# A change to a kernel

A Trainium2 kernel in raw Bass. Each change is traced through the code before it is run; then its result is given, and at the end why.

## The inputs

From the reference program:

~~~python
D_MODEL = 1024
BATCH = 1
SEQ = 256
DEPTH = 2
GRID_W = 64
P_DIM = 256
EPS = 1e-6
A_HEADS = 4
A_DK = 128
A_DV = 128
A_KDIM = A_HEADS * A_DK
A_WIDTH = A_HEADS * A_DV
A_CHUNK = 64
B_HEADS = 8
B_HEADDIM = 64
B_WIDTH = B_HEADS * B_HEADDIM
B_GROUPS = 2
B_STATE = 128
B_CONV = 5
B_CONV_DIM = B_WIDTH + 2 * B_GROUPS * B_STATE
B_CHUNK = 128
C_HEADS = 16
C_HEADDIM = 64
C_WIDTH = C_HEADS * C_HEADDIM
NA_ROWS = 8
NA_COLS = 16
NA_COL_BLOCK = 16
NA_KEY_COLS = 32
D_FF = 2816
N_EXPERTS = 8
TOP_K = 2
D_FF_EXPERT = 3584
N_EVEN = (DEPTH + 1) // 2
N_ODD = DEPTH // 2
EVEN_SPLITS = (A_KDIM, A_KDIM, A_KDIM, A_WIDTH, A_WIDTH, B_WIDTH, B_CONV_DIM, B_HEADS, B_HEADS)
EVEN_IN = sum(EVEN_SPLITS)
kernel_name = 'hybrid_hgrn2_ssd_natten_moe_encoder'
~~~

The reference program's inputs, by name, type and shape:

~~~text
x: float32 [1, 256, 1024]
p: float32 [2, 1, 256, 256]
hgrn_lb_raw: float32 [3, 512]
e_norm_mix_pre: float32 [1, 1024]
e_w_in: float32 [1, 1024, 4112]
e_conv_w: float32 [1, 5, 1024]
e_conv_b: float32 [1, 1024]
e_A_log: float32 [1, 2, 8]
e_dt_bias: float32 [1, 2, 8]
e_D: float32 [1, 8]
e_a_norm: float32 [1, 128]
e_b_norm: float32 [1, 512]
e_w_out: float32 [1, 1024, 1024]
e_norm_mix_post: float32 [1, 1024]
e_norm_ffn_pre: float32 [1, 1024]
e_w_ffn_gate: float32 [1, 1024, 2816]
e_w_ffn_up: float32 [1, 1024, 2816]
e_w_ffn_down: float32 [1, 2816, 1024]
e_norm_ffn_post: float32 [1, 1024]
o_norm_mix_pre: float32 [1, 1024]
o_w_qkv: float32 [1, 1024, 3072]
o_rpb: float32 [1, 16, 15, 31]
o_w_out: float32 [1, 1024, 1024]
o_norm_mix_post: float32 [1, 1024]
o_norm_ffn_pre: float32 [1, 1024]
o_w_router: float32 [1, 1024, 8]
o_w_exp_gate: float32 [1, 8, 1024, 3584]
o_w_exp_up: float32 [1, 8, 1024, 3584]
o_w_exp_down: float32 [1, 8, 3584, 1024]
o_norm_ffn_post: float32 [1, 1024]
ple_norm_in: float32 [2, 1024]
ple_w_gate: float32 [2, 1024, 1024]
ple_w_proj: float32 [2, 256, 1024]
ple_norm_post: float32 [2, 1024]
~~~

## The kernel

This version passes the check below. Parts that the changes do not touch are left out, as marked.

~~~python
from contextlib import ExitStack
import concourse.bass as bass
import numpy as np
from concourse import mybir
P = 128
SEQ = 256
NT = SEQ // P
D = 1024
KT = D // P
GRID_W = 64
EPS = 1e-6
A_HEADS, A_DK = 4, 128
B_HEADS, B_HD, B_GROUPS, B_CONV = 8, 64, 2, 5
C_HEADS, C_HD = 16, 64
# ... lines 15 to 19 left out
WIN = 3 * RPB_W + GRID_W
P_DIM = 256
H = 512
UNIT = 2048
RAW, SPLIT = 6, 3
FF_STEP = 256
# ... lines 26 to 36 left out
U_WIN = 0
U_WOUT0 = U_WIN + 16
U_FFN = U_WOUT0 + 4
U_PLE0 = U_FFN + 3 * FF_STEPS
U_QKV = U_PLE0 + 5
U_WOUT1 = U_QKV + 12
U_MOE = U_WOUT1 + 4
U_STEP = U_MOE + 4 - RAW
U_TAIL = U_MOE + 4
# ... lines 46 to 72 left out
def trunk(nc, a, out):
    ctx = ExitStack()
    with ctx:
# ... lines 76 to 78 left out
        hi = [sb(f"hi{i}", [P, UNIT], F32R) for i in range(SPLIT)]
        lo = [sb(f"lo{i}", [P, UNIT], F32R) for i in range(SPLIT)]
# ... lines 81 to 219 left out
        S = {}
        for n in (
# ... lines 222 to 225 left out
                "hF_turned hT_hi_done hT_lo_done hi_ready ident_ready inverse_a items_ready job_evac job_exp "
# ... lines 227 to 242 left out
        def used(eng, u, turns=None):
            eng.wait_ge(S["unit_used"], unit_count(u + 1, turns))
# ... lines 245 to 251 left out
        rev = nc.dram_tensor("rpb_reversed", (C_HEADS, RPB_H), F32, kind="Internal").ap()
        @block.sync
        def _(sp):
            def load(u, src, k, turns=None):
                if u >= RAW:
                    sp.wait_ge(S["lo_ready"], unit_count(u - RAW + 1, turns))
                sp.dma_start(views(raw[u % RAW], k), src).then_inc(raw_in[u % RAW], 16)
# ... lines 259 to 282 left out
            for hf in range(2):
                for c in range(2):
                    load(U_WOUT0 + 2 * hf + c, rows(e_w_out, 4 * hf, 4, c * H, H), 4)
            for m, w in enumerate((w_g, w_u)):
                load(U_FFN + m, rows(w, 0, KT, 0, FF_STEP), KT)
            with sp.Fori(0, (FF_STEPS - 1) // 2) as it:
                for b in range(2):
                    for m, w in enumerate((w_g, w_u)):
                        src = w[:, bass.ds(it * (2 * FF_STEP) + (b + 1) * FF_STEP, FF_STEP)].rearrange("(k p) n -> p k n", p=P)
                        load(U_FFN + 2 + 3 * b + m, src, KT, it)
                    src = w_d[bass.ds(it * (2 * FF_STEP) + b * FF_STEP, FF_STEP), :].rearrange("(k p) n -> p k n", p=P)
                    load(U_FFN + 2 + 3 * b + 2, src, 2, it)
# ... lines 295 to 302 left out
            square(o_w_out, U_WOUT1, 2)
            def gu(e, f, u, turns):
                for m, name in enumerate(("o_w_exp_gate", "o_w_exp_up")):
                    w = a[name][0]
                    for hf in range(2):
                        src = w[bass.ds(e, 1), hf * H:(hf + 1) * H, bass.ds(f * H, H)] \
                            .rearrange("e (k p) n -> p (e k) n", p=P)
                        load(u + 2 * m + hf, src, 4, turns)
            def dn(e, f, u, turns):
                w = a["o_w_exp_down"][0]
                for hf in range(2):
                    src = w[bass.ds(e, 1), bass.ds(f * H + hf * 256, 256), :] \
                        .rearrange("e (k p) n -> p (e k) n", p=P)
                    load(u + hf, src, 2, turns)
            def item(e, turns):
                gu(e, 0, U_MOE, turns)
                with sp.Fori(1, FE_STEPS) as f:
                    gu(e, f, U_MOE + 4 - RAW, turns + f)
                    dn(e, f - 1, U_MOE + 8 - RAW, turns + f)
                dn(e, FE_STEPS - 1, U_MOE + 4, turns + (FE_STEPS - 1))
# ... lines 323 to 329 left out
            ple(U_MOE, 1, n_items * FE_STEPS)
# ... lines 331 to 336 left out
        def _(pool):
# ... lines 338 to 345 left out
            def bcast(dst, src, n, s):
                pool.dma_start(dst, src.partition_broadcast(P)).then_inc(S[s], 16)
# ... lines 348 to 454 left out
            for r in range(SEQ // GRID_W):
                src = bass.AP(tensor=rev.tensor,
                              offset=RPB_H - 1 - (NA_ROWS - 1 - r) * RPB_W - (NA_COLS - 1) - (WIN - 1),
                              ap=[[1, GRID_W], [RPB_H, C_HEADS], [1, WIN]])
                pool.dma_start(win[(r % 2) * GRID_W:(r % 2 + 1) * GRID_W, r // 2, :, :], src).then_inc(S["win_in"], 16)
# ... lines 460 to 464 left out
            for t in range(NT):
                for h in range(C_HEADS):
                    base_ap = win[:, t, h, :]
                    src = bass.AP(tensor=base_ap.tensor, offset=base_ap.offset + WIN - 1,
                                  ap=[list(base_ap.ap[0]), [-RPB_W, 4], [-1, GRID_W]])
                    ins = pool.tensor_copy(bias[:, h, t, :].rearrange("p (r c) -> p r c", c=GRID_W), src)
# ... lines 471 to 490 left out
                      allow_small_or_imprecise_dtypes=True).then_inc(S["moe_consts"], 1)
            pool.memset(acc[:, :, :], 0.0).then_inc(S["moe_consts"], 1)
            pool.memset(y_hi[:, :].bitcast(F32), 0.0).then_inc(S["moe_init"], 1)
            pool.memset(y_lo[:, :].bitcast(F32), 0.0).then_inc(S["moe_init"], 1)
            pool.memset(selT[:, :].bitcast(F32), 0.0).then_inc(S["moe_init"], 1)
            load_gain(6)
            pool.wait_ge(S["xgh_done"], 1)
            pool.tensor_tensor(xg_lo[:, :, :], xn[:, :, :], xg_hi[:, :, :].bitcast(F32), ALU.subtract).then_inc(S["xgl_done"], 1)
        @block.scalar
        def _(act):
            steps = [0]
            A = act.activation
            def link(ins):
                steps[0] += 1
                ins.then_inc(S["act_step"], 1)
                act.wait_ge(S["act_step"], steps[0])
            def round_hi(u, turns=None):
                act.wait_ge(raw_in[u % RAW], 16 * (u // RAW + 1) if turns is None else turns * 16 + 16 * (u // RAW + 1))
                if u >= SPLIT:
                    act.wait_ge(S["unit_used"], unit_count(u - SPLIT + 1, turns))
                A(hi[u % SPLIT][:, :], raw[u % RAW][:, :], ACT.Copy).then_inc(S["hi_ready"], 1)
# ... lines 512 to 517 stand in the diff
                act.wait_ge(S["sq_done"], 4 * r + 4)
                act.wait_ge(S["eps_added"], r + 1)
                for t in range(NT):
                    ins = A(root[:, t:t + 1], sums[:, 2 + t:3 + t], ACT.Sqrt, bias=sums_e[:, t:t + 1])
                ins.then_inc(S["root_done"], 1)
# ... lines 523 to 530 stand in the diff
                    for b in range(2):
                        kt = 2 * j + b
                        sc_ = 1.0 if gain is None else vcol[:, gain + kt:gain + kt + 1]
                        ins = A(hT_hi[:, kt, :], turn_bank(m, j)[:, b * SEQ:(b + 1) * SEQ], ACT.Copy, scale=sc_)
                    ins.then_inc(S["hT_hi_done"], 1)
            act.wait_ge(S["consts"], 1)
            roots(0, lambda t, hf: x[:, t, hf * H:(hf + 1) * H], lambda k: act.wait_ge(S["x_in"], 16 * NT),
                  lambda t, hf: vgz[:, hf, t, :])
            round_hi(0)
            act.wait_ge(S["vcol_ready"], 1)
            turned(0, V_GAIN["mix0"])
            act.wait_ge(S["ident_ready"], 1)
            A(ident_r[:, :], ident[:, 0:16], ACT.Copy)
            act.wait_ge(S["wdt_in"], 16)
            A(wdt_hi[:, :, :], wdt[:, :, :], ACT.Copy).then_inc(S["wdt_hi_done"], 1)
            def evac_group(c):
                name = WIN_GROUPS[c][0]
                used(act, U_WIN + 2 * c + 1)
                for b in range(2):
                    bank = B[2 * (c % 2) + b]
                    if name in ("ff", "fb"):
                        g = G[0] if name == "ff" else G[1]
# ... lines 553 to 584 left out
            def ahead(end, turns=None):
                while nxt[0] < end:
                    round_hi(nxt[0], turns)
                    nxt[0] += 1
            for c in range(9):
                ahead(min(U_WIN + 2 * c + SPLIT, U_WOUT0))
# ... lines 591 to 626 left out
            def group_squares(g):
                for t in range(NT):
                    act.wait_ge(S["second_gated" if g else "first_gated"], t + 1)
                    k = 8 + 2 * t + g
                    ins = A(squ[:, t, g * 256:(g + 1) * 256], xn[:, t, H + g * 256:H + (g + 1) * 256], ACT.Square,
                            accum_out=nrm[:, k:k + 1])
                return ins
            for h in range(B_HEADS):
                act.wait_ge(S["rbc_used"], h + 1)
                A(Lb[h % 2][:, 0:768], Lb[h % 2][:, 0:768], ACT.Exp).then_inc(S["l_exp"], 1)
                if 1 <= h <= 3:
                    ahead(U_WOUT0 + h)
                if h == 4:
                    turned(1, None, (0, 1))
                if h == 5:
                    act.wait_ge(S["y_pe"], 4)
                    for t in range(NT):
                        A(xn[:, t, H:H + 256], Y_BANKS[0][t][:, 0:256], ACT.Copy).then_inc(S["y_copied"], 1)
                if h == 7:
                    group_squares(0)
            A(root[:, NT:], ones[:, 0:1], ACT.Sqrt)
            link(group_squares(1))
# ... lines 649 to 659 stand in the diff
                used(act, U_FFN + 1 if c == 0 else U_FFN + 3 * c, loop)
                for j in range(2):
                    ins = A(ffs[:, j, :], B[2 * b + j][:, 0:SEQ], ACT.Silu)
                ins.then_inc(S["ff_silu"], 1)
                act.wait_ge(S["ff_mul"], k(c + 1))
                A(ffh[b][:, :, :], ffs[:, :, :], ACT.Copy).then_inc(S["ff_hi"], 1)
            ff_evac(0, 0)
            with act.Fori(0, (FF_STEPS - 1) // 2) as it:
                for b in range(2):
                    for m in range(3):
                        round_hi(U_FFN + 3 + 3 * b + m, it)
                    ff_evac(1 + b, (1 + b) % 2, it)
            def p_turned_hi(n):
                act.wait_ge(S["p_turned"], n + 1)
                A(pT_hi[n][:, :, :], P_BANK[n][:, :].rearrange("p (k t) -> p k t", k=2), ACT.Copy).then_inc(S["pT_hi_done"], 1)
            nxt[0] = U_PLE0
            p_turned_hi(0)
            ahead(U_PLE0 + SPLIT)
            def bank_y(t, hf):
                return B[4 + 2 * t + hf][:, :]
            post(1, bank_y, lambda k: act.wait_ge(S["ff_quarter"], k + 1) if k < 3 else used(act, U_PLE0 - 1))
            norm(2)
            turned(3, V_GAIN["ple0"])
            def ple(n, u0, turns=None):
                ahead(u0 + 5, turns)
                for k, (t, hf) in enumerate(QUARTERS):
                    used(act, u0 + 2 + 2 * hf, turns)
                    A(gate[n][:, t, hf * H:(hf + 1) * H], GATE_BANKS[n][k][:, :], ACT.Sigmoid).then_inc(S["sig_done"], 1)
                    if k == 1 and n == 0:
                        ahead(U_QKV + 1)
                post(2 if n == 0 else 5, lambda t, hf: gate[n][:, t, hf * H:(hf + 1) * H],
# ... lines 691 to 693 left out
            ahead(U_QKV + SPLIT)
            turned(4, V_GAIN["mix1"])
            def qkv_evac(c):
                used(act, U_QKV + 2 * c + 1)
# ... lines 698 to 701 left out
                        k0 = 4 * (c % 2) + 2 * b
                        ins = A(dst[:, k0:k0 + 2, :], bank[:, :].rearrange("p (k t) -> p k t", k=2), ACT.Copy)
                    else:
                        ins = A(vc[:, b, (c - 4) * H:(c - 3) * H], bank[:, :], ACT.Copy)
                ins.then_inc(S["qkv_evac"], 1)
            for c in range(6):
                ahead(U_QKV + 2 * c + 2 + SPLIT)
                qkv_evac(c)
            for i in range(C_HEADS + 1):
                if i < C_HEADS:
                    act.wait_ge(S["nm_done"], i + 1)
                    if i >= 2:
                        act.wait_ge(S["pt_done"], i - 1)
                    for t in range(NT):
                        ins = A(pr[i % 2][:, t, :], sc[i % 2][:, t, :], ACT.Exp, bias=nmax[:, i, t:t + 1],
                                accum_out=den[:, t, i:i + 1])
                        ins.then_inc(S["e_done"], 1)
                if i:
                    h = i - 1
                    act.wait_ge(S["pt_done"], h + 1)
                    if h >= 2:
                        act.wait_ge(S["oc_done"], h - 1)
# ... lines 724 to 730 stand in the diff
                act.wait_ge(S["hF_turned"], j + 1)
                A(hF[:, 2 * j:2 * j + 2, :], B[6 + j % 2][:, :].rearrange("p (k t) -> p k t", k=2),
                  ACT.Copy).then_inc(S["hF_copied"], 1)
            act.wait_ge(S["xg_ready"], 4)
            A(xg_hi[:, :, :], xn[:, :, :], ACT.Copy).then_inc(S["xgh_done"], 1)
            act.wait_ge(S["top_done"], 1)
            A(r1[:, 1, :, 0:1], r1[:, 0, :, 0:1], ACT.Exp).then_inc(S["top_exp"], 1)
            def gather_evac(k):
                act.wait_ge(S["gath_done"], k)
                for b in range(2):
                    ins = A(he_hi[:, 4 * b:4 * b + 4, :], B[5 + b][:, :].rearrange("p (k s) -> p k s", k=4), ACT.Copy)
                ins.then_inc(S["geh"], 1)
            def silu(u, turns):
                used(act, u + 1, turns)
                A(es[:, :], B[0][:, :], ACT.Silu).then_inc(S["esilu"], 1)
            def turned_hi(u):
                act.wait_ge(S["eturned"], u)
                A(eT_hi[:, :, :], B[4][:, :].rearrange("p (k s) -> p k s", k=4), ACT.Copy).then_inc(S["ehi"], 1)
            def y_high(i):
                used(act, U_MOE - 1, i * FE_STEPS)
                act.wait_ge(S["comb_done"], i + 1)
                act.wait_ge(S["selT_copied"], i + 1)
# ... lines 753 to 759 left out
            with act.Fori(0, n_items) as i:
                turns = i * FE_STEPS
                round_hi(U_MOE + 1, turns)
                round_hi(U_MOE + 2, turns)
                y_high(i)
                round_hi(U_MOE + 3, turns)
                round_hi(U_MOE + 4, turns)
                silu(U_MOE, turns)
# ... lines 768 to 782 left out
            nxt[0] = U_MOE + 1
            ahead(U_MOE + SPLIT, all_turns)
            post(4, lambda t, hf: acc[:, t, hf * H:(hf + 1) * H], lambda k: act.wait_ge(S["moe_acc"], k + 1))
            norm(5)
            turned(6, V_GAIN["ple1"])
            ple(1, U_MOE, all_turns)
        @block.vector
        def _(dve):
# ... lines 791 to 798 left out
            def take_lo(u, turns=None):
                dve.wait_ge(S["hi_ready"], unit_count(u + 1, turns))
                TT(lo[u % SPLIT][:, :], raw[u % RAW][:, :], hi[u % SPLIT][:, :].bitcast(F32),
                   ALU.subtract).then_inc(S["lo_ready"], 1)
            nxt = [0]
            def ahead(end, turns=None):
                while nxt[0] < end:
                    take_lo(nxt[0], turns)
                    nxt[0] += 1
            def inverse_roots(r):
                dve.wait_ge(S["root_done"], r + 1)
                link(dve.reciprocal(rstd[:, :], root[:, 0:NT]))
            def add_eps(r):
                dve.wait_ge(S["sq_done"], 4 * r + 2)
                TS(sums_e[:, :], sums[:, 0:2], EPS, None, ALU.add).then_inc(S["eps_added"], 1)
            def norm(n):
                add_eps(2 * n)
                inverse_roots(2 * n)
                for t in range(NT):
                    ins = TS(diags[n][:, t, :], ident[:, :], rstd[:, t:t + 1], None, ALU.mult)
                ins.then_inc(S["diag_ready"], 1)
            def turned(m, gain=None, js=range(4)):
                for j in js:
                    dve.wait_ge(S["hT_hi_done"], 4 * m + j + 1)
                    for b in range(2):
                        kt = 2 * j + b
                        src, top = turn_bank(m, j)[:, b * SEQ:(b + 1) * SEQ], hT_hi[:, kt, :].bitcast(F32)
                        if gain is None:
                            ins = TT(hT_lo[:, kt, :], src, top, ALU.subtract)
# ... lines 828 to 834 stand in the diff
                    cols = slice(hf * H, (hf + 1) * H)
                    dve.wait_ge(S["sq_done"], 4 * r + k + 1)
# ... lines 837 to 842 stand in the diff
                    STT(x[:, t, cols], xn[:, t, cols], rstd[:, t:t + 1], x[:, t, cols],
                        ALU.mult, ALU.add).then_inc(S["x_ready"], 1)
            dve.wait_ge(S["vcol_t"], 1)
            dve.tensor_copy(vcol[:, :], B[7][:, 0:V_N]).then_inc(S["vcol_ready"], 1)
            dve.wait_ge(S["vcol_ready"], 1)
            raw3 = vcol[:, V_LB:V_LB + 12].rearrange("p (l h) -> p l h", l=3)
            link(TT(lbt[:, 6, :], raw3[:, 0, :], raw3[:, 1, :], ALU.max))
            link(TT(lbt[:, 7, :], lbt[:, 6, :], raw3[:, 2, :], ALU.max))
            for l in range(3):
                ins = TT(lbt[:, l, :], raw3[:, l, :], lbt[:, 7, :], ALU.subtract)
            ins.then_inc(S["gates_done"], 1)
            norm(0)
            ahead(1)
            turned(0, V_GAIN["mix0"])
            dve.wait_ge(S["wdt_hi_done"], 1)
            TT(wdt_lo[:, :, :], wdt[:, :, :], wdt_hi[:, :, :].bitcast(F32), ALU.subtract).then_inc(S["wdt_lo_done"], 1)
            def lower_bounds():
                dve.wait_ge(S["logs_done"], 1)
                link(TT(lbt[:, 6, :], lbt[:, 3, :], lbt[:, 4, :], ALU.add))
                link(TT(lbt[:, 6, :], lbt[:, 6, :], lbt[:, 5, :], ALU.add))
                link(dve.reciprocal(lbt[:, 7, :], lbt[:, 6, :]))
# ... lines 864 to 955 left out
            def conv(b):
                dve.wait_ge(S["win_evac"], 4 + 2 * b)
                made = [0] * 4
                for j in range(B_CONV):
                    for i in range(4):
                        ct = 4 * b + i
                        src, dst = cin[:, i, j:j + SEQ], cout[:, ct, :]
                        w = vcol[:, V_CW + 8 * j + ct:V_CW + 8 * j + ct + 1]
                        if j == 0:
                            ins = TS(dst, src, w, vcol[:, V_CB + ct:V_CB + ct + 1], ALU.mult, ALU.add)
                        else:
                            dve.wait_ge(S["dve_step"], made[i])
                            ins = STT(dst, src, w, dst, ALU.mult, ALU.add)
# ... lines 969 to 972 left out
            for c in range(9):
                ahead(min(U_WIN + 2 * c + SPLIT, U_WOUT0))
# ... lines 975 to 1043 left out
            for h in range(B_HEADS + 1):
# ... lines 1045 to 1047 left out
                    scores(h - 1)
                if 2 <= h <= 4:
                    ahead(U_WOUT0 + h - 1)
                if h == 5:
                    turned(1, None, (0, 1))
            dve.wait_ge(S["y_pe"], B_HEADS)
            dve.wait_ge(S["dxs_done"], 2)
            ob = [xn[:, t, H + 256:D] for t in range(NT)]
            for t in range(NT):
                n = mark(TT(ob[t], Y_BANKS[1][t][:, 0:256], tmpn[:, t, 256:], ALU.add))
            dve.wait_ge(S["dve_step"], n)
            for t in range(NT):
                TT(ob[t], ob[t], vgz[:, 2, t, 256:], ALU.mult).then_inc(S["second_gated"], 1)
            dve.wait_ge(S["root_b"], 1)
            dve.wait_ge(S["bnb_in"], 16)
            link(dve.reciprocal(nrm[:, 8:12], nrm[:, 8:12]))
            for g in range(B_GROUPS):
                for t in range(NT):
                    c = slice(g * 256, (g + 1) * 256)
                    k = 8 + 2 * t + g
                    v = xn[:, t, H + g * 256:H + (g + 1) * 256]
                    ins = STT(v, v, nrm[:, k:k + 1], bnb[:, c], ALU.mult, ALU.mult)
# ... lines 1070 to 1080 stand in the diff
                dve.wait_ge(S["ff_silu"], k(c + 1))
                for j in range(2):
                    ins = TT(ffs[:, j, :], ffs[:, j, :], B[2 * b + j][:, SEQ:], ALU.mult)
                ins.then_inc(S["ff_mul"], 1)
                dve.wait_ge(S["ff_hi"], k(c + 1))
                TT(ffl[b][:, :, :], ffs[:, :, :], ffh[b][:, :, :].bitcast(F32), ALU.subtract).then_inc(S["ff_lo"], 1)
            ff_evac(0, 0)
            with dve.Fori(0, (FF_STEPS - 1) // 2) as it:
                for b in range(2):
                    for m in range(3):
                        take_lo(U_FFN + 3 + 3 * b + m, it)
                    ff_evac(1 + b, (1 + b) % 2, it)
            def p_turned_lo(n):
                dve.wait_ge(S["pT_hi_done"], n + 1)
                TT(pT_lo[n][:, :, :], P_BANK[n][:, :].rearrange("p (k t) -> p k t", k=2), pT_hi[n][:, :, :].bitcast(F32),
                   ALU.subtract).then_inc(S["pT_lo_done"], 1)
            nxt[0] = U_PLE0
            p_turned_lo(0)
            ahead(U_PLE0 + SPLIT)
            def bank_y(t, hf):
                return B[4 + 2 * t + hf][:, :]
            post(1, bank_y)
            norm(2)
            turned(3, V_GAIN["ple0"])
            def ple(n, u0, turns=None):
                ahead(u0 + 5, turns)
                for k, (t, hf) in enumerate(QUARTERS):
# ... lines 1108 to 1110 left out
                    if k == 1 and n == 0:
                        ahead(U_QKV + 1)
                post(2 if n == 0 else 5, lambda t, hf: gate[n][:, t, hf * H:(hf + 1) * H])
            ple(0, U_PLE0)
            norm(3)
            ahead(U_QKV + SPLIT)
            turned(4, V_GAIN["mix1"])
            for c in range(6):
                ahead(U_QKV + 2 * c + 2 + SPLIT)
            for h in range(C_HEADS):
                dve.wait_ge(S["s_done"], h + 1)
                if h >= 2:
                    dve.wait_ge(S["e_done"], 2 * (h - 1))
                link(STT(sc[h % 2][:, :, :].rearrange("p t s -> p (t s)"), B[h % 2][:, :], C_HD ** -0.5,
                         bias[:, h, :, :].rearrange("p t s -> p (t s)"), ALU.mult, ALU.add))
                dve.tensor_reduce(nmax[:, h, :], sc[h % 2][:, :, :], AX.X, ALU.max, negate=True).then_inc(S["nm_done"], 1)
            dve.wait_ge(S["e_done"], 2 * C_HEADS)
            link(dve.reciprocal(rden[:, :, :], den[:, :, :]))
            for half in range(2):
                dve.wait_ge(S["oc_done"], 8 * half + 8)
                for t in range(NT):
                    r_ = rden[:, t, 8 * half:8 * half + 8].rearrange("p (h o) -> p h o", o=1).to_broadcast([P, 8, C_HD])
                    TT(xn[:, t, half * H:(half + 1) * H].rearrange("p (h c) -> p h c", c=C_HD),
                       B[4 + 2 * half + t][:, :].rearrange("p (h c) -> p h c", c=C_HD), r_, ALU.mult).then_inc(S["oc_norm"], 1)
            turned(5)
            ahead(U_MOE + 1)
            post(3, bank_src)
            add_eps(2 * 4)
            inverse_roots(2 * 4)
            dve.wait_ge(gb_in[0], 16 * 3)
            for t, hf in QUARTERS:
                cols = slice(hf * H, (hf + 1) * H)
                STT(xn[:, t, cols], x[:, t, cols], rstd[:, t:t + 1], gb[0][:, cols], ALU.mult, ALU.mult) \
                    .then_inc(S["xg_ready"], 1)
            dve.wait_ge(S["lg_done"], 1)
            link(dve.tensor_copy(lg[:, :, :], B[5][:, 0:16].rearrange("p (t e) -> p t e", t=NT)))
            for t in range(NT):
                n = mark(dve.max(mx8[:, t, :], lg[:, t, :]))
            dve.wait_ge(S["dve_step"], n)
            TT(r1[:, 0, :, 0:1], mx8[:, :, 1:2], mx8[:, :, 0:1], ALU.subtract).then_inc(S["top_done"], 1)
            for t in range(NT):
                n = mark(dve.max_index(ix8[:, t, :], mx8[:, t, :], lg[:, t, :]))
            dve.wait_ge(S["dve_step"], n)
            link(dve.tensor_copy(ixf[:, :, :], ix8[:, :, :]))
            dve.wait_ge(S["moe_consts"], 3)
            iota8 = iota_f[:, 0:8].rearrange("p (a b e) -> p a b e", a=1, b=1)
            link(TT(oh[:, :, :, :], iota8.to_broadcast([P, NT, 2, 8]),
                    ixf[:, :, 0:2].rearrange("p t (c o) -> p t c o", o=1).to_broadcast([P, NT, 2, 8]), ALU.is_equal))
            TT(msk[:, :, :], oh[:, :, 0, :], oh[:, :, 1, :], ALU.add).then_inc(S["mask_done"], 1)
            dve.wait_ge(S["top_exp"], 1)
            link(TS(r1[:, 2, :, 0:1], r1[:, 1, :, 0:1], 1.0, None, ALU.add))
            link(dve.reciprocal(r1[:, 3, :, 0:1], r1[:, 2, :, 0:1]))
# ... lines 1163 to 1207 left out
            def product(k, u, turns):
                dve.wait_ge(S["esilu"], k)
                used(dve, u + 3, turns)
# ... lines 1211 to 1235 left out
            with dve.Fori(0, n_items) as i:
                turns = i * FE_STEPS
                take_lo(U_MOE + 1, turns)
                take_lo(U_MOE + 2, turns)
                y_low(i)
                take_lo(U_MOE + 3, turns)
                take_lo(U_MOE + 4, turns)
                product(turns + 1, U_MOE, turns)
# ... lines 1244 to 1263 left out
            nxt[0] = U_MOE + 1
            ahead(U_MOE + SPLIT, all_turns)
            add_item(n_items + 0, S["moe_acc"])
            post(4, lambda t, hf: acc[:, t, hf * H:(hf + 1) * H])
            norm(5)
            turned(6, V_GAIN["ple1"])
            ple(1, U_MOE, all_turns)
        @block.tensor
        def _(pe):
            def mm(o, l, r, first, last=False):
                return pe.matmul(o, l, r, start=first, stop=last, skip_group_check=True)
            def mm3(o, l, r, first, last=False):
                mm(o, l[0], r[0], first)
                mm(o, l[0], r[1], False)
                return mm(o, l[1], r[0], False, last)
            def unit_ready(u, turns=None):
                pe.wait_ge(S["lo_ready"], unit_count(u + 1, turns))
            def parts(u, k):
                return views(hi[u % SPLIT], k), views(lo[u % SPLIT], k)
            def turn(m, src_ready, n=None, js=range(4)):
                src_ready()
                for j in js:
                    if j >= 2 and m != 1:
                        pe.wait_ge(S["hT_lo_done"], 4 * m + j - 1)
                    for b in range(2):
                        for t in range(NT):
                            kt = 2 * j + b
                            o = turn_bank(m, j)[:, b * SEQ + t * P:b * SEQ + (t + 1) * P]
                            cols = slice(kt * P, (kt + 1) * P)
                            if n is None:
                                ins = pe.transpose(o, xn[:, t, cols], ident[:, :])
                            else:
                                ins = mm(o, x[:, t, cols], diags[n][:, t, :], b == 0 and t == 0, True)
# ... lines 1297 to 1302 stand in the diff
                    for kk in range(4):
                        o = banks[ct // 2][:, (ct % 2) * SEQ:(ct % 2 + 1) * SEQ]
                        l = [v[:, kk, ct * P:(ct + 1) * P] for v in w]
                        r = [hT_hi[:, 4 * hf + kk, :], hT_lo[:, 4 * hf + kk, :]]
                        ins = mm3(o, l, r, hf == 0 and kk == 0 and ct % 2 == 0, hf == 1 and kk == 3)
                return ins
            def tokens_still(u, k, kt0, outs, src, first, last, n_cols=H):
                w = parts(u, k)
                for bank, t, c0 in outs:
                    for kk in range(k):
                        l = [v[:, kt0 + kk, t * P:(t + 1) * P] for v in src]
                        r = [v[:, kk, c0:c0 + n_cols] for v in w]
                        ins = mm3(bank[:, 0:n_cols], l, r, first and kk == 0, last and kk == k - 1)
                return ins
            hT = (hT_hi[:, :, :], hT_lo[:, :, :])
            pe.wait_ge(S["ident_ready"], 1)
            pe.wait_ge(S["vrow_in"], 16 * 8)
            pe.transpose(B[7][:, 0:V_N], vrow, ident[0:V_N, 0:V_N]).then_inc(S["vcol_t"], 1)
            pe.wait_ge(S["vcol_ready"], 1)
            turn_norm(0, 0)
            def job(j):
                d, lv = JOBS[j]
                pe.wait_ge(S["job_mul"], j + 1)
                E = EB[JBUF[j][0] % 4]
                for n, w in enumerate(JBANK[j]):
                    if w >= 4:
                        pe.wait_ge(S["job_evac"], w - 3)
                    bank = B[4 + w % 4]
                    own = slice(n * P, (n + 1) * P)
                    for h in range(A_HEADS):
                        if lv == 0:
                            eq, ek = (E, EB[JBUF[j][1] % 4]) if d == 0 else (EB[JBUF[j][1] % 4], E)
                            l, r = ek[:, h, own], eq[:, h, own]
                        elif lv < 128:
                            l = r = E[:, h, own]
                        else:
# ... lines 1339 to 1345 stand in the diff
                if c >= 2:
                    pe.wait_ge(S["win_evac"], c - 1)
# ... lines 1348 to 1353 stand in the diff
                        ins = tokens_still(u, 4, 4 * hf, [(banks[t], t, 0) for t in range(NT)], hT, hf == 0, hf == 1)
                    ins.then_inc(S["unit_used"], 1)
                if c == 2:
                    pe.wait_ge(S["wdt_lo_done"], 1)
                    for t in range(NT):
                        for kt in range(KT):
                            l = [v[:, kt, t * P:(t + 1) * P] for v in hT]
                            ins = mm3(B[5][:, t * 16:(t + 1) * 16], l, [wdt_hi[:, kt, :], wdt_lo[:, kt, :]],
                                      t == 0 and kt == 0, kt == KT - 1)
                    ins.then_inc(S["dt_mm"], 1)
                if c >= JOB_ROUND0:
                    if c == JOB_ROUND0:
                        pe.wait_ge(S["dt_ready"], 1)
                    for j in (2 * (c - JOB_ROUND0), 2 * (c - JOB_ROUND0) + 1):
                        job(j)
            pe.wait_ge(S["dt_ready"], 3)
            pe.wait_ge(S["win_evac"], 7)
            for t in range(NT):
                mm(B[0][:, 16 * t:16 * t + 8], le, acs[:, t, 0:8], t == 0, True)
                mm(B[0][:, 16 * t + 8:16 * t + 16], lt[:, :], acs[:, t, 8:16], False, True)
            mm(B[0][:, 32:48], ones[:, :], acs[:, 0, :], False, True).then_inc(S["cols_done"], 1)
# ... lines 1375 to 1399 left out
                             s_ == 0, True)
            ins.then_inc(S["g_done"], 1)
            for t in range(NT):
                for ct in range(4):
                    ins = pe.transpose(B[6 + t][:, ct * P:(ct + 1) * P], cout[:, ct, t * P:(t + 1) * P], ident[:, :])
            ins.then_inc(S["xs_turned"], 1)
            pe.wait_ge(S["win_evac"], 8)
            rbc(0)
            rbc(1)
            pe.wait_ge(S["xs_copied"], 1)
            for h in range(B_HEADS):
                if h + 2 < B_HEADS:
                    rbc(h + 2)
                if h == 3:
                    turn(1, lambda: pe.wait_ge(S["mix_a"], 2), None, (0, 1))
                pe.wait_ge(S["w_done"], h + 1)
                W, g = Wb[h % 2], h // 4
                c = slice((h % 4) * B_HD, (h % 4 + 1) * B_HD)
                for t, blocks in ((0, ((0, 0), (3, 0), (4, 1))), (1, ((1, 0), (2, 1), (5, 1)))):
                    for n, (blk, s_) in enumerate(blocks):
                        ins = mm(Y_BANKS[g][t][:, c], W[:, blk * P:(blk + 1) * P],
# ... lines 1421 to 1427 stand in the diff
                                 hf == 0, hf == 1).then_inc(S["unit_used"], 1)
                if hf == 0:
# ... lines 1430 to 1449 stand in the diff
                ins.then_inc(S["unit_used"], 1)
            def ff_down(u, b, turns, first, last=False):
                unit_ready(u, turns)
                w = parts(u, 2)
                for k, (t, hf) in enumerate(QUARTERS):
                    for j in range(2):
                        l = [ffh[b][:, j, t * P:(t + 1) * P], ffl[b][:, j, t * P:(t + 1) * P]]
                        ins = mm3(B[4 + 2 * t + hf][:, :], l, [v[:, j, hf * H:(hf + 1) * H] for v in w],
                                  first and j == 0)
                    if last and k < 3:
                        ins.then_inc(S["ff_quarter"], 1)
                return ins.then_inc(S["unit_used"], 1)
            def ff_step(c, b, loop=None, first=False):
                k = lambda v: v if loop is None else loop * 2 + v
                base = U_FFN + 2 + 3 * (c - 1)
                for m in range(2):
                    ff_up(base + m, m, b, loop)
# ... lines 1467 to 1473 stand in the diff
                ff_step(1, 1, it)
                ff_step(2, 0, it)
            def turn_p(n):
                pe.wait_ge(S["p_in"], 16 * (n + 1))
                for k in range(2):
                    for t in range(NT):
                        ins = pe.transpose(P_BANK[n][:, k * SEQ + t * P:k * SEQ + (t + 1) * P],
                                           pin[n][:, t, k * P:(k + 1) * P], ident[:, :])
                ins.then_inc(S["p_turned"], 1)
            def ple_proj(n, u, turns=None):
                unit_ready(u, turns)
                pe.wait_ge(S["pT_lo_done"], n + 1)
# ... lines 1486 to 1496 stand in the diff
            pe.wait_ge(S["ff_lo"], FF_STEPS)
            ff_down(U_PLE0 - 1, 0, None, False, True)
            ple_proj(0, U_PLE0)
# ... lines 1500 to 1506 stand in the diff
                    pe.wait_ge(S["qkv_evac"], c - 1)
# ... lines 1508 to 1513 stand in the diff
                        ins = tokens_still(u, 4, 4 * hf, [(banks[t], t, 0) for t in range(NT)], hT, hf == 0, hf == 1)
                    ins.then_inc(S["unit_used"], 1)
            pe.wait_ge(S["qkv_evac"], 6)
            def attn_scores(h):
                if h >= 2:
                    pe.wait_ge(S["nm_done"], h - 1)
                p0, kt = C_HD * (h % 2), h // 2
                for t in range(NT):
                    ins = mm(B[h % 2][:, t * SEQ:(t + 1) * SEQ], qcT[p0:p0 + C_HD, kt, t * P:(t + 1) * P],
                             kcT[p0:p0 + C_HD, kt, :], t == 0, True)
                ins.then_inc(S["s_done"], 1)
            def attn_turn(h):
                pe.wait_ge(S["e_done"], 2 * h + 2)
                if h >= 2:
                    pe.wait_ge(S["pt_copied"], h - 1)
                for s_ in range(NT):
                    for t in range(NT):
                        ins = pe.transpose(B[2 + h % 2][:, s_ * SEQ + t * P:s_ * SEQ + (t + 1) * P],
                                           pr[h % 2][:, t, s_ * P:(s_ + 1) * P], ident[:, :])
                ins.then_inc(S["pt_done"], 1)
            def attn_out(h):
# ... lines 1535 to 1549 left out
            square(U_WOUT1, 5)
            for j in range(4):
# ... lines 1552 to 1554 left out
                for b in range(2):
                    for t in range(NT):
                        kt = 2 * j + b
                        ins = pe.transpose(B[6 + j % 2][:, b * SEQ + t * P:b * SEQ + (t + 1) * P],
                                           xn[:, t, kt * P:(kt + 1) * P], ident[:, :])
# ... lines 1560 to 1562 left out
            for t in range(NT):
                for kt in range(KT):
                    ins = mm(B[5][:, t * 8:t * 8 + 8], hF[:, kt, t * P:(t + 1) * P], wr[:, kt, :],
                             t == 0 and kt == 0, kt == KT - 1)
# ... lines 1567 to 1573 left out
            def gather(k):
# ... lines 1575 to 1577 left out
                for kt in range(KT):
                    for t in range(NT):
                        for n, v in enumerate((xg_hi, xg_lo)):
                            ins = mm(B[5 + kt // 4][:, (kt % 4) * P:(kt % 4 + 1) * P], v[:, t, kt * P:(kt + 1) * P],
                                     sel[:, t, :], kt % 4 == 0 and t == 0 and n == 0, t == NT - 1 and n == 1)
# ... lines 1583 to 1598 left out
            def down(u, turns, k, first=False):
                pe.wait_ge(S["elo"], k)
                for n in range(2):
                    unit_ready(u + n, turns)
                    w = parts(u + n, 2)
                    for hf in range(2):
                        for kk in range(2):
                            l = [v[:, 2 * n + kk, :] for v in (eT_hi, eT_lo)]
                            ins = mm3(B[2 + hf][:, :], l, [v[:, kk, hf * H:(hf + 1) * H] for v in w], first and n == 0 and kk == 0)
# ... lines 1608 to 1620 left out
            with pe.Fori(0, n_items) as i:
                turns = i * FE_STEPS
                pe.wait_ge(S["gel"], i + 1)
                gate_up(U_MOE, turns)
# ... lines 1625 to 1631 left out
                gate_up(U_MOE + 4, turns)
                pe.wait_ge(S["selT_copied"], i + 2)
                down(U_MOE + 8, turns, turns + 1, True)
# ... lines 1635 to 1645 left out
            ple_proj(1, U_MOE, all_turns)
            turn_norm(6, 5)
            ple_gate(1, U_MOE + 1, 6, all_turns)
# ... lines 1649 to 1666 left out
~~~

## The check

Each version is built for the chip and then run in the instruction-level simulator with its race detector on. The run must end, and the outputs must be finite and agree with the reference within bounds. A version can fail by a data race, a semaphore race, a deadlock, NaN or inf, wrong values, a read of memory that it has not written, or a refusal by the build. The simulator fills memory that was never written with NaN and refuses most reads of bytes that still belong to an earlier tile.

## Change 1, to the kernel above

~~~diff
--- before.py
+++ after.py
@@ -512,6 +512,8 @@
             def roots(r, src, ready, junk=lambda t, hf: xn[:, t, hf * H:(hf + 1) * H], between=None):
                 A(root[:, NT:], ones[:, 0:1], ACT.Sqrt)
                 for k, (t, hf) in enumerate(QUARTERS):
+                    if k == 2 and between:
+                        between()
                     ready(k)
                     A(junk(t, hf), src(t, hf), ACT.Square, scale=D ** -0.5,
                       accum_out=sums[:, k:k + 1]).then_inc(S["sq_done"], 1)
@@ -523,8 +525,8 @@
             def norm(n):
                 roots(2 * n, lambda t, hf: x[:, t, hf * H:(hf + 1) * H],
                       lambda k: act.wait_ge(S["x_ready"], 4 * (n - 1) + k + 1))
-            def post(n, src, ready):
-                roots(2 * n + 1, src, ready)
+            def post(n, src, ready, between=None):
+                roots(2 * n + 1, src, ready, between=between)
             def turned(m, gain=None, js=range(4)):
                 for j in js:
                     act.wait_ge(S["turned"], 4 * m + j + 1)
@@ -649,11 +651,12 @@
             A(nrm[:, 8:12], nrm[:, 8:12], ACT.Sqrt, scale=2.0 / H, bias=epsc[:, :]).then_inc(S["root_b"], 1)
             ahead(U_WOUT0 + 4)
             turned(1, None, (2, 3))
-            ahead(U_FFN + SPLIT)
+            ahead(U_FFN + 1)
             def bank_src(t, hf):
                 return B[2 * hf + t][:, :]
-            post(0, bank_src, lambda k: used(act, U_WOUT0 + (2 if k < 2 else 3)))
+            post(0, bank_src, lambda k: used(act, U_WOUT0 + (2 if k < 2 else 3)), lambda: ahead(U_FFN + 2))
             norm(1)
+            ahead(U_FFN + SPLIT)
             turned(2, V_GAIN["ffn0"])
             def ff_evac(c, b, loop=None):
                 k = lambda v: v if loop is None else loop * 2 + v
@@ -724,7 +727,7 @@
                     A(prT[h % 2][:, :, :], B[2 + h % 2][:, :].rearrange("p (s t) -> p s t", s=NT),
                       ACT.Copy).then_inc(S["pt_copied"], 1)
             turned(5)
-            ahead(U_MOE + 1)
+            ahead(U_MOE - 1)
             post(3, bank_src, lambda k: used(act, U_WOUT1 + (1 if k < 2 else 3)))
             norm(4)
             for j in range(4):
@@ -828,7 +831,7 @@
                         else:
                             ins = STT(hT_lo[:, kt, :], src, vcol[:, gain + kt:gain + kt + 1], top, ALU.mult, ALU.subtract)
                     ins.then_inc(S["hT_lo_done"], 1)
-            def post(n, src):
+            def post(n, src, between=None):
                 g, r = n if n < 4 else n + 1, 2 * n + 1
                 dve.wait_ge(gb_in[g % 2], 16 * (g // 2 + 1))
                 for k, (t, hf) in enumerate(QUARTERS):
@@ -837,6 +840,8 @@
                     TT(xn[:, t, cols], src(t, hf), gb[g % 2][:, cols], ALU.mult)
                     if k == 1:
                         add_eps(r)
+                        if between:
+                            between()
                 inverse_roots(r)
                 for t, hf in QUARTERS:
                     cols = slice(hf * H, (hf + 1) * H)
@@ -1070,11 +1075,12 @@
                 ins.then_inc(S["mix_b"], 1)
             ahead(U_WOUT0 + 4)
             turned(1, None, (2, 3))
-            ahead(U_FFN + SPLIT)
+            ahead(U_FFN + 1)
             def bank_src(t, hf):
                 return B[2 * hf + t][:, :]
-            post(0, bank_src)
+            post(0, bank_src, lambda: ahead(U_FFN + 2))
             norm(1)
+            ahead(U_FFN + SPLIT)
             turned(2, V_GAIN["ffn0"])
             def ff_evac(c, b, loop=None):
                 k = lambda v: v if loop is None else loop * 2 + v
@@ -1297,6 +1303,8 @@
                     ins.then_inc(S["turned"], 1)
             def turn_norm(m, n):
                 turn(m, lambda: pe.wait_ge(S["diag_ready"], n + 1 if n < 4 else n), n)
+            def half_turned(m, hf):
+                pe.wait_ge(S["hT_lo_done"], 4 * m + 2 * hf + 2)
             def weights_still(u, hf, banks):
                 w = parts(u, 4)
                 for ct in range(4):
@@ -1339,7 +1347,6 @@
                             l, r = (E[:, h, 0:P], E[:, h, P:]) if d == 0 else (E[:, h, P:], E[:, h, 0:P])
                         ins = mm(bank[:, h * P:(h + 1) * P], l, r, h == 0, True)
                 ins.then_inc(S["job_pe"], 1)
-            pe.wait_ge(S["hT_lo_done"], 4)
             for c, (name, _) in enumerate(WIN_GROUPS):
                 still = name not in ("v", "g", "z")
                 banks = [B[2 * (c % 2)], B[2 * (c % 2) + 1]]
@@ -1348,6 +1355,7 @@
                 for hf in range(2):
                     u = U_WIN + 2 * c + hf
                     unit_ready(u)
+                    half_turned(0, hf)
                     if still:
                         ins = weights_still(u, hf, banks)
                     else:
@@ -1421,7 +1429,7 @@
                                  xsn[:, s_, h * B_HD:(h + 1) * B_HD], h % 4 == 0 and n == 0, n == 2)
                 ins.then_inc(S["y_pe"], 1)
             for hf in range(2):
-                pe.wait_ge(S["hT_lo_done"], 4 + 2 * hf + 2)
+                half_turned(1, hf)
                 for c in range(2):
                     unit_ready(U_WOUT0 + 2 * hf + c)
                     tokens_still(U_WOUT0 + 2 * hf + c, 4, 4 * hf, [(B[2 * c + t], t, 0) for t in range(NT)], hT,
@@ -1430,20 +1438,21 @@
                     for g in range(B_GROUPS):
                         turn(1, lambda: pe.wait_ge(S["mix_b"], g + 1), None, (2 + g,))
             def square(u0, m):
-                pe.wait_ge(S["hT_lo_done"], 4 * m + 4)
                 for c in range(2):
                     for hf in range(2):
                         u = u0 + 2 * c + hf
                         unit_ready(u)
+                        half_turned(m, hf)
                         tokens_still(u, 4, 4 * hf, [(B[2 * c + t], t, 0) for t in range(NT)], hT,
                                      hf == 0, hf == 1).then_inc(S["unit_used"], 1)
             turn_norm(2, 1)
-            pe.wait_ge(S["hT_lo_done"], 12)
-            def ff_up(u, m, b, turns):
+            def ff_up(u, m, b, turns, first=False):
                 unit_ready(u, turns)
                 w = parts(u, KT)
                 for j in range(2):
                     for kt in range(KT):
+                        if first and j == 0 and kt % 2 == 0:
+                            pe.wait_ge(S["hT_lo_done"], 8 + kt // 2 + 1)
                         l = [v[:, kt, j * P:(j + 1) * P] for v in w]
                         ins = mm3(B[2 * b + j][:, m * SEQ:(m + 1) * SEQ], l, [hT_hi[:, kt, :], hT_lo[:, kt, :]],
                                   m == 0 and kt == 0, kt == KT - 1)
@@ -1467,7 +1476,7 @@
                 pe.wait_ge(S["ff_lo"], k(c))
                 ff_down(base + 2, 1 - b, loop, first)
             for m in range(2):
-                ff_up(U_FFN + m, m, 0, None)
+                ff_up(U_FFN + m, m, 0, None, m == 0)
             ff_step(1, 1, None, True)
             ff_step(2, 0)
             with pe.Fori(1, (FF_STEPS - 1) // 2) as it:
@@ -1486,11 +1495,11 @@
                 outs = [(PROJ_BANKS[n][k], t, hf * H) for k, (t, hf) in enumerate(QUARTERS)]
                 tokens_still(u, 2, 0, outs, (pT_hi[n][:, :, :], pT_lo[n][:, :, :]), True, True).then_inc(S["unit_used"], 1)
             def ple_gate(n, u0, m, turns=None):
-                pe.wait_ge(S["hT_lo_done"], 4 * m + 4)
                 for c in range(2):
                     for hf in range(2):
                         u = u0 + 2 * c + hf
                         unit_ready(u, turns)
+                        half_turned(m, hf)
                         tokens_still(u, 4, 4 * hf, [(GATE_BANKS[n][2 * c + t], t, 0) for t in range(NT)], hT,
                                      hf == 0, hf == 1).then_inc(S["unit_used"], 1)
             turn_p(0)
@@ -1500,7 +1509,6 @@
             turn_norm(3, 2)
             ple_gate(0, U_PLE0 + 1, 3)
             turn_norm(4, 3)
-            pe.wait_ge(S["hT_lo_done"], 20)
             for c in range(6):
                 banks = [B[2 * (c % 2)], B[2 * (c % 2) + 1]]
                 if c >= 2:
@@ -1508,6 +1516,7 @@
                 for hf in range(2):
                     u = U_QKV + 2 * c + hf
                     unit_ready(u)
+                    half_turned(4, hf)
                     if c < 4:
                         ins = weights_still(u, hf, banks)
                     else:
~~~

### Trace

1. The hunks in order.
- ACT `roots`: new `between`, called before `ready(2)`; touches no buffer by itself.
- ACT `post`: passes `between` on.
- ACT after mixer 0: `ahead(U_FFN + SPLIT)` becomes `ahead(U_FFN + 1)`, then `ahead(U_FFN + 2)` inside post(0), then `ahead(U_FFN + SPLIT)` after norm(1). Touches hi, raw, `hi_ready`, `unit_used`.
- ACT after attention: `ahead(U_MOE + 1)` becomes `ahead(U_MOE - 1)`.
- DVE `post`: `between` after `add_eps` at k == 1.
- DVE after mixer 0: the same split of `ahead` as on ACT; touches lo and `lo_ready`.
- PE: new `half_turned(m, hf)`, waiting on `hT_lo_done`.
- PE input projection: the full wait of 4 goes, `half_turned(0, hf)` comes in; banks B[0..3].
- PE first output projection: the same wait by name.
- PE `square`: full wait becomes a half wait; B[0..3].
- PE `ff_up`: waits per kt pair in the first unit; B[0], B[1].
- PE `ple_gate` and the qkv loop: full wait becomes a half wait; GATE_BANKS and B[0..3].

2. Unit numbers. `D_FF` 2816 over `FF_STEP` 256 gives FF_STEPS = 11. U_WIN = 0, U_WOUT0 = 16, U_FFN = 20, U_PLE0 = 20 + 33 = 53, U_QKV = 58, U_WOUT1 = 70, U_MOE = 74. `ahead(end)` runs `while nxt[0] < end`, so end is exclusive.

3. Does the split around post(0) stall? ACT: `ahead(21)` rounds unit 20, which needs unit_used 18 (unit 17 consumed). Squares 0 and 1 wait for unit 18 consumed, `used(act, U_WOUT0 + 2)`, so unit_used 19. Then `between` rounds unit 21, which needs unit_used 21 - 3 + 1 = 19, already met. Squares 2 and 3 need unit_used 20, for which PE consumes unit 19; that was rounded by `ahead(U_WOUT0 + 4)`. After norm(1), unit 22 needs unit_used 20, met.

4. DVE on the same stretch: take_lo(20), the products for k = 0 and 1, `add_eps` (waits sq_done 4r + 2), then take_lo(21), waiting for hi_ready 22. ACT supplies that after square 1 and needs nothing from DVE beyond earlier units. Next, product 2 waits sq_done 4r + 3. ACT's `eps_added` wait comes after all four squares, and DVE has incremented it by then. norm(1) on ACT waits for x_ready and eps_added, both issued by DVE before its take_lo(22). No cycle closes here. The added take_lo writes lo[21 % 3] = lo[0], last read by unit 18; hi_ready 22 follows the ACT wait for unit 18 consumed. That closes the overwrite.

5. Does a half wait cover its operands? Half hf reads kt 4hf to 4hf + 3. `turned` writes kt = 2j + b and increments once per j, so hf = 0 needs j = 0, 1 and count 4m + 2; hf = 1 needs 4m + 4. `half_turned` gives 4m + 2·hf + 2 exactly. For `ff_up`, kt = 0, 2, 4, 6 wait 9, 10, 11, 12, each covering its pair; m = 2 gives the base 8. The second j and the second unit run after count 12. hT_hi is covered too, since DVE's increment follows its wait on `hT_hi_done`.

6. Could a projection now write a bank that ACT or DVE still read for j = 2, 3? The early half writes B[0], B[1] in the input projection, `square`, `ff_up` and qkv, and GATE_BANKS[n][0..1] in `ple_gate`. The Trainium skill's PSUM page says that two engines on one bank and quadrant collide, so an overlap with `turn_bank` would fail. The definitions of `turn_bank` and GATE_BANKS are left out, so this stays undecided. Nothing printed shows an overlap, and the analogous final turn uses `B[6 + j % 2]`.

7. First output projection: `half_turned(1, hf)` waits 4 + 2·hf + 2, the same value as the removed line. Nothing changes.

8. The attention tail on ACT. In the qkv loop the last call is `ahead(U_QKV + 2 * c + 2 + SPLIT)` with c = 5: 58 + 10 + 2 + 3 = 73, so units up to 72 are rounded and nxt is 73. The attention loop as printed up to `turned(5)` calls no `ahead`. Then the changed `ahead(U_MOE - 1)` is `ahead(73)`: it rounds nothing. Before the change, `ahead(75)` rounded units 73 and 74 here.

9. Who rounds unit 73 now? The next ACT line is `post(3, bank_src, lambda k: used(act, U_WOUT1 + (1 if k < 2 else 3)))`, and it passes no `between`, so `if k == 2 and between:` does nothing. For k = 0, 1 the wait is unit 71 consumed, which is possible. For k = 2 the wait is `used(act, 73)`: `unit_used` must count unit 73.

10. Follow unit 73. PE in `square(U_WOUT1, 5)` takes c = 0: 70, 71; c = 1: 72, 73. At u = 73 it runs `unit_ready(73)`, which needs `lo_ready` to count unit 73. DVE still runs `ahead(U_MOE + 1)`, and take_lo(73) waits `dve.wait_ge(S["hi_ready"], unit_count(u + 1, turns))`. The increment for unit 73 is `.then_inc(S["hi_ready"], 1)` in ACT's `round_hi(73)`, which no ACT line before the k = 2 wait issues.

11. Could some other increment or an unseen line rescue it? `unit_count` is left out, but each of the three engines counts the same unit with turns None, so the three waits mean unit 73 rounded, subtracted and consumed. The hunk at old line 724 prints the seven lines from the prT copy to `for j in range(4)` without a gap, so no hidden ACT line stands between `turned(5)` and `post`. The Overview page of the Trainium skill says that each engine has its own instruction stream and meets the others only through semaphores; ACT cannot pass its own wait to reach later rounding.

12. Result of the cycle: ACT waits for PE's use of unit 73, PE waits for DVE's low part of it, and DVE waits for ACT's high part. DVE is in fact stuck at take_lo(73), before its `post(3, bank_src)`. This occurs on every schedule.

13. Weighing. The split around the first feed-forward closes, and the half waits cover their operands. A bank overlap in step 6 is possible only through lines not printed. The missing rounding of unit U_WOUT1 + 3 is certain from printed lines: `ahead` stops one unit short of what `post(3)` waits for. The forecast is a deadlock at the end of the attention layer's output projection.

Verdict before the run: it deadlocks (chance of passing: 2 in 100).

### Result

The version deadlocked.

~~~text
DeadlockException: Deadlock detected!
simulate(): machine quiescent with 11 timeline(s) still parked — deadlock:
  Core 0: DVE waits for ACT, ACT waits for PE, PE waits for DVE.
  The program has branches, so an instruction said to be still to come may never run.
  Core 0: DVE is stuck at I-2350 (TensorTensor, kernel.py:804): hi_ready (Sem139) is 73 and must be >= 74. ACT I-1342 (Activation, kernel.py:511) would add 1, but comes 30 instructions after I-1279, where ACT is stuck; 15 more instructions would add to it.
  Core 0: ACT is stuck at I-1279 (Activation, kernel.py:518): unit_used (Sem195) is 73 and must be >= 74. PE I-5465 (Matmult, kernel.py:1280) would add 1, but comes 24 instructions after I-5441, where PE is stuck; 23 more instructions would add to it.
  Core 0: PE is stuck at I-5441 (EventSemaphore, just before kernel.py:1280): lo_ready (Sem150) is 73 and must be >= 74. DVE I-2350 (TensorTensor, kernel.py:804) would add 1, but DVE is stuck at it; 17 more instructions would add to it.
  Core 0: PL is stuck at I-637 (DMACopy, kernel.py:359): x_ready (Sem208) is 12 and must be >= 16. DVE I-2367 (TensorScalarPtr, kernel.py:848) would add 1, but comes 9 i
~~~

## Trying a fix

Steps 9 to 12 found this: `hi_ready`, `unit_used` and `lo_ready` all stand at 73 and need 74, unit 73's count. Unit 74 must also be rounded: DVE takes it before `add_eps`, which ACT's `roots` awaits. Only ACT's bound `U_MOE + 1` supplies both.

~~~diff
--- before.py
+++ after.py
@@ -728,5 +728,5 @@
                       ACT.Copy).then_inc(S["pt_copied"], 1)
             turned(5)
-            ahead(U_MOE - 1)
+            ahead(U_MOE + 1)
             post(3, bank_src, lambda k: used(act, U_WOUT1 + (1 if k < 2 else 3)))
             norm(4)
~~~

ACT rounds 73 after unit 70 is consumed and 74 after unit 71; PE supplies both from units rounded earlier, so the cycle opens. The bound matches DVE's, and the item loop starts at unit 75. The half waits and the feed-forward split stay. The last `ple_gate`, not reached before, could still collide in left-out bank definitions; since earlier uses of the half wait ran without a report, that risk seems small. Chance of passing: 87 in 100.

The patched version passed the check.

The pass confirms that bound `U_MOE + 1` opens the cycle; the patched version was not run on a chip. It cures the fault and gives up postponing ACT's rounding of units 73 and 74 there; no hunk left in was tested alone. In the cause, "Only ACT's bound `U_MOE + 1` supplies both" is false: after unit 73, unit 74 may also be rounded later than there, as long as it is before ACT's `eps_added` wait.

## Why change 1 failed

A producer must issue its increment before any wait of its own that depends on it; the rule comes from the code and the message. What protected the unchanged lines was the passing kernel's longer exclusive bound before the post. A chip would hang too: the Trainium skill's page on debugging hangs names an unsatisfiable set of semaphore waits as a usual cause.

The trace in hindsight. Steps 8 to 10 decided it. One detail in step 6 is false: "The early half writes B[0], B[1] in the input projection, `square`, `ff_up` and qkv". In `ff_up` the early writes are those of j = 0 with b = 0, so B[0] alone; j = 1 follows the wait for 12. Nor is the turn into `B[6 + j % 2]` the final one, since `turn_norm(6, 5)` follows it. In step 4, "DVE has incremented it by then" is not ordered: ACT may reach that wait first, and the wait still ends because DVE's `add_eps` needs nothing that ACT issues after square 1. Step 6 rested on the left-out `turn_bank` and GATE_BANKS and left its question open. The patched version keeps those early half waits and passed, which settles that doubt for the simulator, not for a chip. Step 11 inferred `unit_count`, whose body is left out; the message's counts confirm it.

To carry over. When a change postpones increments, as by moving the bound of a prefetch, check at each later wait of that engine that what it waits for does not need, directly or through another engine, an increment that the engine has yet to issue. Do so at every call site moved, including one given no callback.
